# A change to a kernel

A Trainium2 kernel in raw Bass. Each change is traced through the code before it is run; then its result is given, and at the end why.

## The inputs

From the reference program:

~~~python
D_MODEL = 1024
BATCH = 1
SEQ = 1024
DEPTH = 1
DEC_BATCH = 8
DEC_SEQ = 16
PAST_LEN = 256
CHUNK = 64
MIX_WIDTH = D_MODEL
POOL_WIDTH = MIX_WIDTH // 2
POOL_GROUPS = 4
POOL_GROUP_DIM = POOL_WIDTH // POOL_GROUPS
POOL_WINDOWS = (2, 4, 8, 16)
POOL_HIST = max(POOL_WINDOWS) - 1
GMLP_WIDTH = MIX_WIDTH - POOL_WIDTH
GMLP_HEADS = 4
GMLP_HEAD_DIM = GMLP_WIDTH // GMLP_HEADS
GMLP_CHUNK = 128
PEER_HEADS = 8
PEER_NKEYS = 128
PEER_EXPERTS = PEER_NKEYS * PEER_NKEYS
PEER_TOPK = 16
PEER_DKEY = 256
PEER_DHALF = PEER_DKEY // 2
PEER_BLOCK = 256
N_MOD = 6
EPS = 1e-6
kernel_name = "hybrid_pool_gmlp_peer_stream_step"
_drawn_inputs = setup_inputs
def setup_inputs(seed: int = 0) -> dict:
    key = jax.random.key(seed)
    ks = jax.random.split(key, 24)
    f32 = jnp.float32
    nrm = lambda k, shape, s: (jax.random.normal(k, shape, f32) * s).astype(f32)
    D = D_MODEL
    return {
        "x_prompt": nrm(ks[0], (BATCH, SEQ, D), 1.0),
        "x_sample": nrm(ks[1], (DEC_BATCH, DEC_SEQ, D), 1.0),
        "cache_pool": nrm(ks[2], (DEPTH, DEC_BATCH, POOL_HIST, POOL_WIDTH), 1.0),
        "c_prompt": nrm(ks[3], (BATCH, D), 1.0),
        "c_sample": nrm(ks[4], (DEC_BATCH, D), 1.0),
        "w_ada": nrm(ks[5], (DEPTH, D, N_MOD * D), 0.5 * D ** -0.5),
        "b_ada": nrm(ks[6], (DEPTH, N_MOD * D), 0.01),
        "g_norm1": 1.0 + nrm(ks[7], (DEPTH, D), 0.02),
        "w_in": nrm(ks[8], (DEPTH, D, POOL_WIDTH + 2 * GMLP_WIDTH), D ** -0.5),
        "pool_w": nrm(ks[9], (DEPTH, POOL_GROUPS, POOL_GROUP_DIM, POOL_GROUP_DIM), POOL_GROUP_DIM ** -0.5),
        "pool_scale": 1.0 + nrm(ks[10], (DEPTH, POOL_WIDTH), 0.02),
        "gmlp_norm_g": 1.0 + nrm(ks[11], (DEPTH, GMLP_WIDTH), 0.02),
        "gmlp_ws": nrm(ks[12], (DEPTH, GMLP_HEADS, GMLP_CHUNK, GMLP_CHUNK), GMLP_CHUNK ** -0.5),
        "gmlp_bs": nrm(ks[13], (DEPTH, GMLP_HEADS, GMLP_CHUNK), 0.02),
        "w_out": nrm(ks[14], (DEPTH, MIX_WIDTH, D), MIX_WIDTH ** -0.5),
        "g_norm2": 1.0 + nrm(ks[15], (DEPTH, D), 0.02),
        "peer_wq": nrm(ks[16], (DEPTH, D, PEER_HEADS * PEER_DKEY), D ** -0.5),
        "peer_keys": nrm(ks[17], (DEPTH, PEER_HEADS, 2, PEER_NKEYS, PEER_DHALF), PEER_DHALF ** -0.5),
        "peer_u": nrm(ks[18], (DEPTH, PEER_EXPERTS, D), D ** -0.5),
        "peer_v": nrm(ks[19], (DEPTH, PEER_EXPERTS, D), PEER_HEADS ** -0.5),
        "g_final": 1.0 + nrm(ks[20], (D,), 0.02),
    }
def setup_inputs(seed=0):
    import zlib
    import numpy as np
    out = dict(_drawn_inputs(seed))
    spreads = {}
    factors = {'b_ada': 4.083,
     'g_norm1': 2.884,
     'pool_scale': 8.0,
     'gmlp_norm_g': 7.663,
     'gmlp_bs': 22.408,
     'g_norm2': 24.644,
     'g_final': 8.916}
    for name, (base, spread) in spreads.items():
        noise = np.random.default_rng([zlib.crc32(name.encode()), seed]).standard_normal(out[name].shape)
        drawn = base * np.exp(spread * noise) if base else spread * noise
        out[name] = __import__('jax').numpy.asarray(drawn.astype(out[name].dtype))
    for name, factor in factors.items():
        out[name] = (out[name] * factor).astype(out[name].dtype)
    return out
~~~

## The kernel

This version passes the check below. Parts that the changes do not touch are left out, as marked.

~~~python
import concourse.bass as bass
from concourse import mybir
from contextlib import ExitStack
F32 = mybir.dt.float32
F32R = mybir.dt.float32r
BF16 = mybir.dt.bfloat16
U32 = mybir.dt.uint32
ALU = mybir.AluOpType
ACT = mybir.ActivationFunctionType
AX = mybir.AxisListType
P = 128
D = 1024
KD = D // P
HALF = 512
PROMPT_TILES = 8
TILES = 9
PICKED = 4
DENSE = TILES - PICKED
STREAMS, STEP = 8, 16
HIST = 15
ZW = 1536
GROUPS = 4
HEADS = 8
TOPK = 16
NKEYS = 128
BLOCK = 64
BLOCKS = DENSE * P // BLOCK
BATCH = 8
NEG = -3.0e38
EPS = 1e-6
MODS = 6
SHIFT1, SCALE1, GATE1, SHIFT2, SCALE2, GATE2 = range(MODS)
SHARED = KD * ZW
# ... lines 34 to 36 left out
        self.eng, self.sem, self.base, self.n = eng, sem, 0, 0
    def loop(self, base):
        self.base, self.n = base, 0
# ... lines 40 to 47 left out
def sems(nc, stage, names):
    made = {n: nc.alloc_semaphore(name=f"{stage}_{n}") for n in names.split()}
    return type("Sems", (), made)
def input_weights(shared):
    return shared[:, :].rearrange("p (k n) -> p k n", k=KD)
def query_weights(shared, b):
# ... lines 54 to 62 stand in the diff
def sbuf(nc, ctx, name, shape, dtype=F32):
    return ctx.enter_context(nc.sbuf_tensor(name, shape, dtype))
def psum(nc, ctx, name, shape, dtype=F32):
    return ctx.enter_context(nc.psum_tensor(name, shape, dtype))
def modulation(nc, ctx, c_prompt, c_sample, w_ada, b_ada, g1, g2, ident_in, w_in, shared, mod_rows):
    S = sems(nc, "mod", "c_in ident bias norm_g silu cT_ps cT w0 w1 w2 rows_ps rows scaled stored w_in")
# ... lines 69 to 71 left out
    with ExitStack() as mem:
# ... lines 73 to 75 left out
        ident = sbuf(nc, mem, "ident_a", [P, P])
# ... lines 77 to 79 left out
        rows = sbuf(nc, mem, "mod_rows_sb", [NC, MODS, D])
# ... lines 81 to 86 left out
        def _(sp):
# ... lines 88 to 149 left out
        self.half = j + offset // 2
        self.s = offset % 2
        known = isinstance(j, int)
        self.first = known and self.n == 0
        self.last = self.sample = known and self.n == TILES - 1
# ... lines 155 to 159 left out
    S = sems(nc, "mix", "passed consts early mods_in mods_sample w_out_in x0 x1 r0 r1 ws_ps ws_sb wm bs_rep zero "
                             "sumsq mean rstd h_scaled h hT_ps hT z_ps zp zu zv v_squared v_summed vmean vrstd "
                             "v_scaled vn diff diffT pool pool_mixed gmlp_ps s_biased gmlp_mixed mix mix_read "
                             "x1_ready sumsq2 mean2 rstd2 h2_scaled h2 h2T_ps h2T x1_out0 x1_out1 h2_out h2T_out outs wq")
# ... lines 164 to 169 left out
        ident = sbuf(nc, mem, "ident_b", [P, P])
# ... lines 171 to 183 left out
        sumsq = sbuf(nc, mem, "sumsq", [P, 1])
        mean = sbuf(nc, mem, "mean", [P, 1])
        rstd = sbuf(nc, mem, "rstd", [P, 1])
# ... lines 187 to 192 left out
        uT = sbuf(nc, mem, "uT", [P, GROUPS, P])
# ... lines 194 to 588 left out
def routing(nc, ctx, wq, keys, u_table, v_table, ident_in, shared, h2_rows, h2T_tiles, gate_blocks, picks):
    S = sems(nc, "route", "passed consts wq experts_in iota h2 keys_ps keysT q_ps q qT_ps qT scores "
                               "scores_used shifted exp gate_ready keyed slotsT_ps slotsT left_hot left "
                               "right_hot right place_ps placed out0 out1 dve expert picked row_in used "
                               "u0 u1 u2 u3 u4 u5 u6 u7")
# ... lines 594 to 596 left out
    SUMS = NW + NARROW * 4
    with ExitStack() as mem:
# ... lines 599 to 601 left out
        ident = sbuf(nc, mem, "ident_c", [P, P])
# ... lines 603 to 611 left out
        pair = sbuf(nc, mem, "pair", [P, HEADS, TOPK])
# ... lines 613 to 633 left out
        stored = [S.out0, S.out1]
        ids, idsT, gatesT, acts = picks
        fetched = dense[0][:, :, :].rearrange("p (n i) j -> p n (i j)", n=8)
        token_row = dense[1][:, 0:D // BLOCK, :].rearrange("p i j -> p (i j)")
        row_loaded = [S.u0, S.u1, S.u2, S.u3, S.u4, S.u5, S.u6, S.u7]
        SLOTS = HEADS * TOPK
        BATCHES = P // BATCH
# ... lines 641 to 659 left out
        def _(sp):
# ... lines 661 to 670 left out
            def store(d):
                for half in range(2):
                    sp.wait_ge(S.placed, d * 32 + 2 + 16 * (half + 1))
                    sp.dma_start(gate_blocks[bass.ds(d * 2 + half, 1), :, :, :].rearrange("a p i j -> p (a i j)"),
                                 dense[half][:, :, :].rearrange("p i j -> p (i j)")).then_inc(stored[half], 16)
            for t in range(1, TILES - 1):
                load_h2(t)
            store(0)
# ... lines 679 to 686 stand in the diff
            for d in range(2, DENSE):
                store(d)
            sp.wait_ge(S.experts_in, (3 + DENSE) * 16)
            for half in range(2):
                sp.wait_ge(stored[half], DENSE * 16)
        @block.gpsimd
        def _(pool):
            pool.iota(iota_rank[:, :, :], pattern=[[1, TOPK], [0, TOPK]], base=0, channel_multiplier=0,
                      allow_small_or_imprecise_dtypes=True).then_inc(S.iota, 1)
            pool.iota(iota_keys[:, :, :], pattern=[[1, NKEYS], [0, BATCH]], base=0, channel_multiplier=0,
                      allow_small_or_imprecise_dtypes=True).then_inc(S.iota, 1)
            def fetch(slot):
                if slot >= 8:
                    pool.wait_ge(S.used, slot - 7)
                pool.indirect_dma_start(
                    out=fetched[:, slot % 8, :], out_offset=None, in_=u_table,
                    in_offset=bass.IndirectOffsetOnAxis(ap=ids[:, 0, slot:slot + 1], axis=0))\
# ... lines 704 to 723 left out
        def _(act):
# ... lines 725 to 788 left out
        def _(dve):
# ... lines 790 to 897 left out
            def expert_ids(t):
                dve.wait_ge(S.keyed, t + 1)
                nc.vector.scalar_tensor_tensor(out=slots[:, 0, :, :], in0=slots[:, 0, :, :], scalar=float(NKEYS),
                                               in1=slots[:, 1, :, :], op0=ALU.mult, op1=ALU.add).then_inc(S.expert, 1)
                dve.wait_ge(S.expert, t + 1)
                nc.vector.tensor_copy(ids[:, t, :], slots[:, 0, :, :].rearrange("p h k -> p (h k)"))\
                    .then_inc(S.picked, 1)
            def use(slot):
# ... lines 906 to 912 stand in the diff
                own.then(nc.vector.reciprocal(total[:, :], total[:, :]))
                nc.vector.tensor_tensor(slots[:, 2, :, :], soft[:, :, :],
                                        total[:, :].rearrange("p (h o) -> p h o", o=1)
                                        .to_broadcast([P, HEADS, TOPK]), ALU.mult).then_inc(S.gate_ready, 1)
# ... lines 917 to 953 left out
        def _(pe):
# ... lines 955 to 1029 left out
                product(0, b, range(2, KD))
                if b:
                    scores(0, b - 1)
# ... lines 1033 to 1044 stand in the diff
    TOKENS = DENSE * P
    GROUPS_A = 2
    GROUP = TOKENS // GROUPS_A
    OUTPUTS = 2 * DENSE
# ... lines 1049 to 1073 stand in the diff
        sumsq = sbuf(nc, mem, "sumsq_d", [P, TILES])
# ... lines 1075 to 1126 stand in the diff
                else:
                    dst = y_sample.rearrange("b t d -> (b t) d")
# ... lines 1129 to 1163 stand in the diff
                if n + 4 < TILES:
                    sp.wait_ge(S.summed, n + 1)
                    load_x1(n + 4)
                if n >= 2:
                    sp.wait_ge(S.final, n - 1)
                    store(FINAL[n - 2])
            for n in (TILES - 2, TILES - 1):
                sp.wait_ge(S.final, n + 1)
                store(FINAL[n])
            sp.wait_ge(S.stored, TILES * 16)
# ... lines 1174 to 1212 stand in the diff
            for n in range(TILES + 1):
                if n < TILES:
                    t = FINAL[n]
                    if t >= PICKED:
                        pool.wait_ge(S.y_free, RING + (PAIRS - 1) * OUTPUTS + (t - PICKED) * 2 + 2)
                    elif t == PICKED - 1:
                        pool.wait_ge(S.sums, PICKED * 2)
# ... lines 1220 to 1227 left out
        def _(act):
            def split_h(t):
                nc.scalar.activation(h_hi[:, :, t * P:(t + 1) * P], h_raw[t].rearrange("p (k t) -> p k t", k=KD),
                                     ACT.Copy).then_inc(S.h_hi, 1)
            def uT(e, s):
                act.wait_ge(S.uT_ps, e + 2)
                wait(act, S.act_ps, e * GROUPS_A - GROUPS_A)
                for n in range(2):
# ... lines 1236 to 1277 stand in the diff
                    .then_inc(S.uT_hi, 1)
            for t in range(DENSE):
                split_h(t)
            pairs(act, pair)
            take_sums(PICKED - 1)
# ... lines 1283 to 1289 left out
        def _(dve):
            dve.sem_inc(S.y_free, RING)
            def uT(e, s):
                for n in range(2):
                    dve.wait_ge(S.uT_hi, e * 2 + n + 1)
                    part = slice(n * 4, n * 4 + 4)
                    nc.vector.tensor_tensor(uT_lo[s][:, part, :], uT_ps[:, part, :], uT_hi[s][:, part, :].bitcast(F32),
# ... lines 1297 to 1377 stand in the diff
                pair(c)
            def add_x1(n):
                t = FINAL[n]
                dve.wait_ge(S.weighted, n + 1)
                dve.wait_ge((S.x1_0, S.x1_1, S.x1_2, S.x1_3)[n % 4], n // 4 * 16 + 16)
                nc.vector.tensor_tensor(total(t), total(t), x1[n % 4], ALU.add).then_inc(S.summed, 1)
# ... lines 1384 to 1387 left out
            def normed(n):
# ... lines 1389 to 1392 left out
                nc.vector.scalar_tensor_tensor(out=total(t), in0=total(t), scalar=rstd[:, n:n + 1], in1=g_last,
                                               op0=ALU.mult, op1=ALU.mult).then_inc(S.final, 1)
            def finish(n):
                if 1 <= n <= TILES:
                    add_x1(n - 1)
                if 2 <= n <= TILES + 1:
# ... lines 1399 to 1474 stand in the diff
        mod_rows = nc.dram_tensor("mod_rows", (1 + STREAMS, MODS, D), F32, kind="Internal").ap()
        x1_rows = nc.dram_tensor("x1_rows", (TILES, P, D), F32, kind="Internal").ap()
        h2T_tiles = nc.dram_tensor("h2T_tiles", (TILES, P, D), F32, kind="Internal").ap()
        h2_rows = nc.dram_tensor("h2_rows", (TILES, P, D), F32, kind="Internal").ap()
        sums_rows = nc.dram_tensor("sums_rows", (PICKED, P, D), F32, kind="Internal").ap()
        gate_blocks = nc.dram_tensor("gate_blocks", (BLOCKS, P, NKEYS, BLOCK), F32, kind="Internal").ap()
        shared = ctx.enter_context(nc.sbuf_tensor("shared", [P, SHARED], F32))
        with nc.cleanup_on_exit():
            modulation(nc, ctx, a["c_prompt"], a["c_sample"], a["w_ada"][0], a["b_ada"][0], a["g_norm1"][0],
                       a["g_norm2"][0], a["identity"], a["w_in"][0], shared, mod_rows)
            mixing(nc, ctx, a["x_prompt"], a["x_sample"], a["cache_pool"], a["pool_w"][0],
                   a["pool_scale"][0], a["gmlp_norm_g"][0], a["gmlp_ws"][0], a["gmlp_bs"][0], a["w_out"][0],
# ... lines 1487 to 1493 stand in the diff
                h2_rows, sums_rows, gate_blocks, picks, y_prompt, y_sample)
_INS = ['x_prompt', 'x_sample', 'cache_pool', 'c_prompt', 'c_sample', 'w_ada', 'b_ada', 'g_norm1', 'w_in', 'pool_w',
        'pool_scale', 'gmlp_norm_g', 'gmlp_ws', 'gmlp_bs', 'w_out', 'g_norm2', 'peer_wq', 'peer_keys', 'peer_u',
# ... lines 1497 to 1532 left out
~~~

## The check

Each version is built for the chip and then run in the instruction-level simulator with its race detector on. The run must end, and the outputs must be finite and agree with the reference within bounds. A version can fail by a data race, a semaphore race, a deadlock, NaN or inf, wrong values, a read of memory that it has not written, or a refusal by the build. The simulator fills memory that was never written with NaN and refuses most reads of bytes that still belong to an earlier tile. The race detector takes semaphore waits and drains, with what follows from them, as order. Queue order serves between TensorE's matmuls and transposes, except in the row-tile case below; on another engine it does not order a compute instruction's write after an earlier compute instruction's read, whatever the distance. It also counts as data races, when nothing orders them, two engines on one PSUM bank and 32-partition quadrant, reads included; two matmuls from different row tiles of one tiling mode into one bank and quadrant; and two Pool instructions in which different Q7 cores both read or both write the same 16 partitions, the cores being counted from each operand's start partition. A wait on an engine's compute instruction covers its earlier compute instructions. Most reads of SBUF or PSUM bytes last written under another tensor's name are refused, padding included.

## Change 1, to the kernel above

~~~diff
--- before.py
+++ after.py
@@ -54,9 +54,9 @@
     return shared[:, b * KD * HALF:(b + 1) * KD * HALF].rearrange("p (k n) -> p k n", k=KD)
 def expert_memory(shared):
     ff = shared[:, 0:DENSE * D].rearrange("p (t d) -> p t d", t=DENSE)
-    u0, u1, v = (shared[:, (DENSE + n) * D:(DENSE + n + 1) * D] for n in range(3))
+    u0, u1, row = (shared[:, (DENSE + n) * D:(DENSE + n + 1) * D] for n in range(3))
     rows = [shared[:, (DENSE + 3 + n) * D:(DENSE + 4 + n) * D] for n in range(4)]
-    return ff, [u0, u1], v, rows
+    return ff, [u0, u1], row, rows
 def wait(eng, sem, value):
     if not isinstance(value, int) or value > 0:
         eng.wait_ge(sem, value)
@@ -679,8 +679,8 @@
             load_h2(TILES - 1)
             store(1)
             sp.wait_ge(S.q_ps, TILES * 4)
-            ff, u, v, rows = expert_memory(shared)
-            for dst, src in ((u[0], u_table[0:P, :]), (u[1], u_table[P:2 * P, :]), (v, v_table[0:P, :])):
+            ff, u, row, rows = expert_memory(shared)
+            for dst, src in ((u[0], u_table[0:P, :]), (u[1], u_table[P:2 * P, :]), (row, h2_rows[1, :, :])):
                 sp.dma_start(dst, src).then_inc(S.experts_in, 16)
             for d in range(DENSE):
                 sp.dma_start(ff[:, d, :], h2T_tiles[PICKED + d, :, :]).then_inc(S.experts_in, 16)
@@ -906,7 +906,7 @@
                 dve.wait_ge(row_loaded[slot % 8], slot // 8 * 16 + 16)
                 nc.vector.tensor_tensor_reduce(out=fetched[:, slot % 8, :], in0=fetched[:, slot % 8, :], in1=token_row,
                                                scale=1.0, scalar=0.0, op0=ALU.mult, op1=ALU.add,
-                                               accum_out=acts[:, 0, slot:slot + 1]).then_inc(S.used, 1)
+                                               accum_out=acts[:, slot:slot + 1]).then_inc(S.used, 1)
             def softmax(t):
                 dve.wait_ge(S.exp, t + 1)
                 own.then(nc.vector.tensor_reduce(total[:, :], soft[:, :, :], AX.X, ALU.add))
@@ -1033,12 +1033,19 @@
             turn(0, 3)
             scores(0, 3)
             periods(pe, period)
+def whole_and_rest(nc, mem, name, width):
+    names = [[f"{name}_{{}}{j}{s}" for s in range(2)] for j in range(2)]
+    with ExitStack() as again:
+        whole = [[sbuf(nc, again, n.format("all"), [P, width])[:, :] for n in row] for row in names]
+    rest = [[sbuf(nc, mem, n.format("lo"), [P, width], F32R)[:, :] for n in row] for row in names]
+    return whole, rest
 def experts(nc, ctx, u_table, v_table, g_final, ident_in, shared, mod_rows, x1_rows, h2_rows, sums_rows, gate_blocks,
             picks, y_prompt, y_sample):
-    S = sems(nc, "exp", "passed consts zero h_hi h_lo u0 u1 gates vld uT_ps uT_hi uT_lo act_ps gelu "
-                             "m m_hi m_lo v_hi v_lo y_ps y_free g_last gate2_0 gate2_1 x1_0 x1_1 x1_2 x1_3 weighted summed "
-                             "sumsq mean rstd final stored eye_in eye row_in row0 row1 row2 row3 used kept quad0 quad1 "
-                             "turned slot_act mT spread mixed sums sums_out sums0 sums1 sums2")
+    S = sems(nc, "exp", "passed consts zero h_hi h_lo u0 u1 gates0 gates1 v0 v1 uT_ps uT_hi uT_lo act_ps gelu "
+                             "m m_hi m_lo v_hi0 v_hi1 v_lo0 v_lo1 y_ps y_free g_last gate2_0 gate2_1 "
+                             "x1_0 x1_1 x1_2 x1_3 weighted summed "
+                             "sumsq mean rstd final stored column row_in row0 row1 row2 row3 used quad0 quad1 "
+                             "turned slot_act mT spread0 spread1 mixed0 mixed1 sums sums_out sums0 sums1 sums2")
     EXPERTS = NKEYS * NKEYS
     EB = EXPERTS // P
     PAIRS = EB // 2
@@ -1049,25 +1056,22 @@
     RING = 2
     SEGMENT = PAIRS // PICKED
     PER_PAIR = P // SEGMENT
+    DOTS = (PICKED - 1) * P
     with ExitStack() as mem:
-        ff, u, v, rows = expert_memory(shared)
+        ff, u, token_row, rows = expert_memory(shared)
         ids, idsT, gatesT, acts = picks
         ident = sbuf(nc, mem, "ident_d", [P, P])
         h_hi = sbuf(nc, mem, "h_hi", [P, KD, TOKENS], F32R)
         h_lo = sbuf(nc, mem, "h_lo", [P, KD, TOKENS], F32R)
         uT_hi = [sbuf(nc, mem, f"uT_hi{s}", [P, KD, P], F32R) for s in range(2)]
         uT_lo = [sbuf(nc, mem, f"uT_lo{s}", [P, KD, P], F32R) for s in range(2)]
-        gates = sbuf(nc, mem, "gates", [P, BLOCKS, 2, BLOCK])
-        g = sbuf(nc, mem, "g", [P, TOKENS])
-        m_hi = [sbuf(nc, mem, f"m_hi{s}", [P, TOKENS], F32R) for s in range(3)]
-        m_lo = [sbuf(nc, mem, f"m_lo{s}", [P, TOKENS], F32R) for s in range(3)]
-        v_hi = [sbuf(nc, mem, f"v_hi{s}", [P, D], F32R) for s in range(3)]
-        v_lo = [sbuf(nc, mem, f"v_lo{s}", [P, D], F32R) for s in range(3)]
-        token_row = sbuf(nc, mem, "token_row", [P, D])
-        quads = [[sbuf(nc, mem, f"quad{g}{q}", [P, D]) for q in range(4)] for g in range(2)]
-        sums = sbuf(nc, mem, "sums", [P, D])
-        eye = sbuf(nc, mem, "eye", [P, 32, 32], BF16)
-        slot_act = sbuf(nc, mem, "slot_act", [P, P])
+        gates = [sbuf(nc, mem, f"gates{s}", [P, BLOCKS, 2, BLOCK]) for s in range(2)]
+        m_hi = [[sbuf(nc, mem, f"m_hi{j}{s}", [P, TOKENS], F32R)[:, :] for s in range(2)] for j in range(2)]
+        v_hi = [[sbuf(nc, mem, f"v_hi{j}{s}", [P, D], F32R)[:, :] for s in range(2)] for j in range(2)]
+        m_all, m_lo = whole_and_rest(nc, mem, "m", TOKENS)
+        v_all, v_lo = whole_and_rest(nc, mem, "v", D)
+        quads = [[sbuf(nc, mem, f"quad{g}{q}", [P, D])[:, :] for q in range(4)] for g in range(2)]
+        column = sbuf(nc, mem, "column", [P, 32])
         mT = sbuf(nc, mem, "mT", [P, P])
         spread = sbuf(nc, mem, "spread", [P, 2, 4, 32])
         power = sbuf(nc, mem, "power_d", [P, 1])
@@ -1075,52 +1079,54 @@
         mean = sbuf(nc, mem, "mean_d", [P, TILES])
         rstd = sbuf(nc, mem, "rstd_d", [P, TILES])
         h_raw = [ff[:, t, :] for t in range(DENSE)]
+        sums = quads[1][0]
         x1 = [u[0], u[1], rows[0], rows[1]]
         g_last = rows[2]
-        gate2 = [v, rows[3]]
+        gate2 = [token_row, rows[3]]
         squares = uT_hi[1][:, :, :].rearrange("p k t -> p (k t)")
         FINAL = [*range(PICKED - 1), *range(PICKED, TILES), PICKED - 1]
         def total(t):
             if t >= PICKED:
                 return ff[:, t - PICKED, :]
-            return sums[:, :] if t == PICKED - 1 else quads[0][t][:, :]
+            return sums if t == PICKED - 1 else quads[0][t]
+        u_loaded = [S.u0, S.u1]
+        v_loaded = [S.v0, S.v1]
+        gates_loaded = [S.gates0, S.gates1]
         sums_in = [S.sums0, S.sums1, S.sums2]
         row_loaded = [S.row0, S.row1, S.row2, S.row3]
         quad_loaded = [S.quad0, S.quad1]
+        v_hi_done, v_lo_done = [S.v_hi0, S.v_hi1], [S.v_lo0, S.v_lo1]
+        spread_done = [S.spread0, S.spread1]
+        mixed = [S.mixed0, S.mixed1]
         uT_ps = psum(nc, mem, "uT_ps", [P, KD, P])
         a_ps = [psum(nc, mem, f"a_ps{n}", [P, HALF]) for n in range(GROUPS_A)]
         y_ps = [psum(nc, mem, f"y_ps{n}", [P, HALF]) for n in range(RING)]
         picked_ps = [psum(nc, mem, f"picked_ps{n}", [P, HALF]) for n in range(2)]
         block = mem.enter_context(nc.Block())
-        def buffer(j, parity):
-            return 2 if j else parity
         def pairs(eng, pair):
             for s in range(PICKED):
                 pair(s * SEGMENT, 0, opens=s)
-                with eng.Fori(0, SEGMENT // 2 - 1) as i:
+                looped = SEGMENT // 2 - 1 - int(s == PICKED - 1)
+                with eng.Fori(0, looped) as i:
                     pair(i * 2 + (s * SEGMENT + 1), 1)
                     pair(i * 2 + (s * SEGMENT + 2), 0)
-                pair(s * SEGMENT + SEGMENT - 1, 1)
+                for c in range(looped * 2 + 1, SEGMENT):
+                    pair(s * SEGMENT + c, c % 2)
         @block.sync
         def _(sp):
-            for loaded in (S.u0, S.u1, S.vld):
+            for loaded in (S.u0, S.u1, S.row_in):
                 sp.sem_inc(loaded, 16)
             sp.dma_start(ident[:, :], ident_in).then_inc(S.consts, 16)
-            sp.dma_start(sums[:, :].rearrange("p (c k) -> p c k", c=32),
-                         ident_in[0:32, 0:32].partition_broadcast(P)).then_inc(S.eye_in, 16)
-            sp.dma_start(token_row[:, :], h2_rows[1, :, :]).then_inc(S.row_in, 16)
-            u_loaded = [S.u0, S.u1]
             def load_u(e, s):
                 wait(sp, S.uT_ps, e)
                 sp.dma_start(u[s], u_table[bass.ds(e * P, P), :]).then_inc(u_loaded[s], 16)
-            def load_v(e):
-                wait(sp, S.v_lo, e)
-                sp.dma_start(v, v_table[bass.ds(e * P, P), :]).then_inc(S.vld, 16)
-            def load_gates(c):
-                wait(sp, S.m, c * 2 * GROUPS_A)
-                sp.dma_start(gates[:, :, :, :],
+            def load_v(c, parity, j):
+                sp.dma_start(v_all[j][parity], v_table[bass.ds((c * 2 + j) * P, P), :])\
+                    .then_inc(v_loaded[j], 16)
+            def load_gates(c, parity):
+                sp.dma_start(gates[parity][:, :, :, :],
                              gate_blocks[:, :, bass.ds(c * 2, 2), :].rearrange("n p i j -> p n (i j)"))\
-                    .then_inc(S.gates, 16)
+                    .then_inc(gates_loaded[parity], 16)
             def store(t):
                 if t < PROMPT_TILES:
                     dst = y_prompt[0, t * P:(t + 1) * P, :]
@@ -1129,35 +1135,41 @@
                 sp.dma_start(dst, total(t)).then_inc(S.stored, 16)
             def pair(c, parity, opens=None):
                 last = isinstance(c, int) and c == PAIRS - 1
-                if not (isinstance(c, int) and c == 0):
-                    load_u(c * 2 + 1, 1)
-                    load_v(c * 2)
                 if opens is not None and 1 <= opens < PICKED - 1:
                     sp.wait_ge(S.used, opens * P)
-                    sp.dma_start(token_row[:, :], h2_rows[opens + 1, :, :]).then_inc(S.row_in, 16)
+                    sp.dma_start(token_row, h2_rows[opens + 1, :, :]).then_inc(S.row_in, 16)
                 if not last:
-                    load_u(c * 2 + 2, 0)
-                load_v(c * 2 + 1)
+                    load_u(c * 2 + 3, 1)
                 if opens:
                     sp.wait_ge(S.sums, opens * 2)
-                    sp.dma_start(sums_rows[opens - 1, :, :], sums[:, :]).then_inc(S.sums_out, 16)
+                    sp.dma_start(sums_rows[opens - 1, :, :], sums).then_inc(S.sums_out, 16)
                 if not last:
-                    load_gates(c + 1)
-            load_gates(0)
+                    wait(sp, S.m, c * 2 * GROUPS_A)
+                    load_gates(c + 1, 1 - parity)
+                if not (isinstance(c, int) and c >= PAIRS - 2):
+                    load_u(c * 2 + 4, 0)
+                if not last:
+                    wait(sp, S.y_ps, c * OUTPUTS)
+                    for j in range(2):
+                        load_v(c + 1, 1 - parity, j)
+            for j in range(2):
+                load_v(0, 0, j)
+            load_gates(0, 0)
             pairs(sp, pair)
             def load_x1(n):
                 sp.dma_start(x1[n % 4], x1_rows[FINAL[n], :, :]).then_inc(x1_loaded[n % 4], 16)
             x1_loaded = [S.x1_0, S.x1_1, S.x1_2, S.x1_3]
+            sp.wait_ge(S.used, DOTS)
             sp.dma_start(g_last, g_final.partition_broadcast(P)).then_inc(S.g_last, 16)
+            sp.dma_start(gate2[0], mod_rows[0, GATE2, :].partition_broadcast(P)).then_inc(S.gate2_0, 16)
             for b in range(STREAMS):
                 sp.dma_start(gate2[1][b * STEP:(b + 1) * STEP, :], mod_rows[1 + b, GATE2, :].partition_broadcast(STEP))\
                     .then_inc(S.gate2_1, 16)
             sp.wait_ge(S.uT_ps, EB + 1)
             for n in range(4):
                 load_x1(n)
-            sp.wait_ge(S.v_lo, EB)
-            sp.dma_start(gate2[0], mod_rows[0, GATE2, :].partition_broadcast(P)).then_inc(S.gate2_0, 16)
-            sp.wait_ge(S.mixed, PAIRS * 2)
+            sp.wait_ge(S.mixed0, PAIRS)
+            sp.wait_ge(S.sums_out, 16 * (PICKED - 1))
             for t in range(PICKED - 1):
                 sp.dma_start(total(t), sums_rows[t, :, :]).then_inc(sums_in[t], 16)
             for n in range(TILES):
@@ -1174,39 +1186,49 @@
         @block.gpsimd
         def _(pool):
             pool.memset(power[:, :], -0.5).then_inc(S.zero, 1)
-            def split_v(c, j):
-                e = c * 2 + j
-                b = buffer(j, c % 2)
-                pool.wait_ge(S.v_hi, e + 1)
-                nc.gpsimd.tensor_tensor(v_lo[b][:, :], v, v_hi[b][:, :].bitcast(F32), ALU.subtract).then_inc(S.v_lo, 1)
-            def fetch_u(t, slot):
-                n = (t - 1) * P + slot
+            pool.iota(column[:, :], pattern=[[1, 32]], base=0, channel_multiplier=0,
+                      allow_small_or_imprecise_dtypes=True).then_inc(S.column, 1)
+            def split_v(c):
+                pool.wait_ge(S.v_hi1, c + 1)
+                nc.gpsimd.tensor_tensor(v_lo[1][c % 2], v_all[1][c % 2], v_hi[1][c % 2].bitcast(F32),
+                                        ALU.subtract).then_inc(S.v_lo1, 1)
+            def fetch_u(n):
+                if n >= DOTS:
+                    return
                 if n >= 4:
                     pool.wait_ge(S.used, n - 3)
+                t, slot = n // P + 1, n % P
                 pool.indirect_dma_start(
                     out=rows[n % 4], out_offset=None, in_=u_table,
                     in_offset=bass.IndirectOffsetOnAxis(ap=ids[:, t, slot:slot + 1], axis=0))\
                     .then_inc(row_loaded[n % 4], 16)
-            def fetch_quad(c, half):
-                t, at = c // SEGMENT, c % SEGMENT * 2 + half
-                if c:
-                    pool.wait_ge(S.mixed, (c - 1) * 2 + half + 1)
-                for q in range(4):
-                    token = q * 32 + at
-                    pool.indirect_dma_start(
-                        out=quads[half][q][:, :], out_offset=None, in_=v_table,
-                        in_offset=bass.IndirectOffsetOnAxis(ap=idsT[:, t, token:token + 1], axis=0))\
-                        .then_inc(quad_loaded[half], 16)
+            def fetch_v(c, half, q):
+                t, token = c // SEGMENT, q * 32 + c % SEGMENT * 2 + half
+                if c and half == 1 and q == 0:
+                    pool.wait_ge(S.sums_out, t * 16) if t else None
+                pool.indirect_dma_start(
+                    out=quads[half][q], out_offset=None, in_=v_table,
+                    in_offset=bass.IndirectOffsetOnAxis(ap=idsT[:, t, token:token + 1], axis=0))\
+                    .then_inc(quad_loaded[half], 16)
+            def fetch_half(c, half, n):
+                if c and c < PAIRS:
+                    pool.wait_ge(mixed[half], c)
+                for step, q in enumerate((1, 2, None, 3, None, None, 0, None)):
+                    if q is None:
+                        fetch_u(n)
+                        n += 1
+                    elif c < PAIRS:
+                        fetch_v(c, half, q)
+            for n in range(4):
+                fetch_u(n)
+            for q in (1, 2, 3, 0):
+                fetch_v(0, 0, q)
             pool.wait_ge(S.h_lo, DENSE)
             pool.memset(ff[:, :, :], 0.0).then_inc(S.zero, 1)
             for c in range(PAIRS):
-                t, at = c // SEGMENT + 1, c % SEGMENT * PER_PAIR
-                for half in range(2):
-                    if t < PICKED:
-                        for n in range(PER_PAIR // 2):
-                            fetch_u(t, at + half * (PER_PAIR // 2) + n)
-                    fetch_quad(c, half)
-                    split_v(c, half)
+                fetch_half(c, 1, c * PER_PAIR + 4)
+                fetch_half(c + 1, 0, c * PER_PAIR + 8)
+                split_v(c)
             pool.wait_ge(S.gate2_0, 16)
             pool.wait_ge(S.gate2_1, 16 * STREAMS)
             pool.wait_ge(S.zero, 2)
@@ -1236,42 +1258,39 @@
                     nc.scalar.activation(uT_hi[s][:, n * 4:n * 4 + 4, :], uT_ps[:, n * 4:n * 4 + 4, :], ACT.Copy)\
                         .then_inc(S.uT_hi, 1)
             def split_v(c, parity, j):
-                e = c * 2 + j
-                act.wait_ge(S.vld, e * 16 + 16)
-                if j:
-                    wait(act, S.y_ps, c * OUTPUTS)
-                nc.scalar.activation(v_hi[buffer(j, parity)][:, :], v, ACT.Copy).then_inc(S.v_hi, 1)
-            def weigh(c, parity, j):
-                e = c * 2 + j
-                wait(act, S.m_lo, e * GROUPS_A)
-                for n in range(GROUPS_A):
-                    act.wait_ge(S.act_ps, e * GROUPS_A + n + 1)
-                    nc.scalar.activation(g[:, n * GROUP:(n + 1) * GROUP], a_ps[n][:, 0:GROUP], ACT.Gelu)\
-                        .then_inc(S.gelu, 1)
-                act.wait_ge(S.m, e * GROUPS_A + GROUPS_A)
-                nc.scalar.activation(m_hi[buffer(j, parity)][:, :], g[:, :], ACT.Copy).then_inc(S.m_hi, 1)
+                act.wait_ge(v_loaded[j], c * 16 + 16)
+                nc.scalar.activation(v_hi[j][parity], v_all[j][parity], ACT.Copy).then_inc(v_hi_done[j], 1)
+            def gelu(c, parity, j, n):
+                act.wait_ge(S.act_ps, (c * 2 + j) * GROUPS_A + n + 1)
+                nc.scalar.activation(m_all[j][parity][:, n * GROUP:(n + 1) * GROUP], a_ps[n][:, 0:GROUP],
+                                     ACT.Gelu).then_inc(S.gelu, 1)
+            def round_m(c, parity, j):
+                act.wait_ge(S.m, (c * 2 + j) * GROUPS_A + GROUPS_A)
+                nc.scalar.activation(m_hi[j][parity], m_all[j][parity], ACT.Copy).then_inc(S.m_hi, 1)
             def take_sums(t):
-                act.wait_ge(S.mixed, (t + 1) * SEGMENT * 2)
-                wait(act, S.sums_out, t * 16)
-                if t == 0:
-                    act.wait_ge(S.eye, 1)
+                act.wait_ge(S.mixed1, (t + 1) * SEGMENT)
                 for n in range(2):
                     nc.scalar.activation(sums[:, n * HALF:(n + 1) * HALF], picked_ps[n][:, :], ACT.Copy)\
                         .then_inc(S.sums, 1)
             def pair(c, parity, opens=None):
-                uT(c * 2 + 1, 1)
                 if opens:
                     take_sums(opens - 1)
-                split_v(c, parity, 0)
-                weigh(c, parity, 0)
+                uT(c * 2 + 1, 1)
+                if not (isinstance(c, int) and c <= 1):
+                    act.wait_ge(S.y_ps, (c - 1) * OUTPUTS)
+                gelu(c, parity, 0, 0)
                 if opens is not None:
                     act.wait_ge(S.turned, opens + 1)
-                    wait(act, S.mT, opens)
-                    nc.scalar.activation(slot_act[:, :], picked_ps[0][:, 0:P], ACT.Gelu).then_inc(S.slot_act, 1)
+                    nc.scalar.activation(mT[:, :], picked_ps[0][:, 0:P], ACT.Gelu).then_inc(S.slot_act, 1)
+                gelu(c, parity, 0, 1)
+                round_m(c, parity, 0)
                 if not (isinstance(c, int) and c == PAIRS - 1):
                     uT(c * 2 + 2, 0)
+                split_v(c, parity, 0)
+                gelu(c, parity, 1, 0)
                 split_v(c, parity, 1)
-                weigh(c, parity, 1)
+                gelu(c, parity, 1, 1)
+                round_m(c, parity, 1)
             act.wait_ge(S.uT_ps, 2)
             for n in range(2):
                 nc.scalar.activation(uT_hi[0][:, n * 4:n * 4 + 4, :], uT_ps[:, n * 4:n * 4 + 4, :], ACT.Copy)\
@@ -1297,81 +1316,103 @@
                                             ALU.subtract).then_inc(S.uT_lo, 1)
             def weigh(c, j, n):
                 dve.wait_ge(S.gelu, (c * 2 + j) * GROUPS_A + n + 1)
-                dve.wait_ge(S.gates, c * 16 + 16)
-                part = g[:, n * GROUP:(n + 1) * GROUP].rearrange("p (n j) -> p n j", j=BLOCK)
+                dve.wait_ge(gates_loaded[c % 2], c // 2 * 16 + 16)
+                part = m_all[j][c % 2][:, n * GROUP:(n + 1) * GROUP]\
+                    .rearrange("p (n j) -> p n j", j=BLOCK)
                 per = GROUP // BLOCK
-                nc.vector.tensor_tensor(part, part, gates[:, n * per:(n + 1) * per, j, :], ALU.mult).then_inc(S.m, 1)
-            def rest(c, j, n):
-                b = buffer(j, c % 2)
+                nc.vector.tensor_tensor(part, part, gates[c % 2][:, n * per:(n + 1) * per, j, :], ALU.mult)\
+                    .then_inc(S.m, 1)
+            def rest(c, j):
                 dve.wait_ge(S.m_hi, c * 2 + j + 1)
-                part = slice(n * GROUP, (n + 1) * GROUP)
-                nc.vector.tensor_tensor(m_lo[b][:, part], g[:, part], m_hi[b][:, part].bitcast(F32), ALU.subtract)\
-                    .then_inc(S.m_lo, 1)
-            def collect(c, between):
-                for n in range(OUTPUTS):
-                    dve.wait_ge(S.y_ps, c * OUTPUTS + n + 1)
-                    part = ff[:, n // 2, (n % 2) * HALF:(n % 2 + 1) * HALF]
-                    nc.vector.tensor_tensor(part, part, y_ps[n % RING][:, :], ALU.add).then_inc(S.y_free, 1)
-                    if n in between:
-                        between[n]()
+                nc.vector.tensor_tensor(m_lo[j][c % 2], m_all[j][c % 2], m_hi[j][c % 2].bitcast(F32),
+                                        ALU.subtract).then_inc(S.m_lo, 1)
+            def split_v(c):
+                dve.wait_ge(S.v_hi0, c + 1)
+                nc.vector.tensor_tensor(v_lo[0][c % 2], v_all[0][c % 2], v_hi[0][c % 2].bitcast(F32),
+                                        ALU.subtract).then_inc(S.v_lo0, 1)
+            def collect(c, n):
+                if c < 0:
+                    return
+                dve.wait_ge(S.y_ps, c * OUTPUTS + n + 1)
+                part = ff[:, n // 2, (n % 2) * HALF:(n % 2 + 1) * HALF]
+                nc.vector.tensor_tensor(part, part, y_ps[n % RING][:, :], ALU.add).then_inc(S.y_free, 1)
             def use(c, k):
-                t, slot = c // SEGMENT + 1, c % SEGMENT * PER_PAIR + k
-                n = (t - 1) * P + slot
+                n = c * PER_PAIR + k
+                if n >= DOTS:
+                    return
+                t, slot = n // P + 1, n % P
                 if slot == 0:
                     dve.wait_ge(S.row_in, t * 16)
+                    dve.wait_ge(S.turned, t)
                 dve.wait_ge(row_loaded[n % 4], n // 4 * 16 + 16)
-                nc.vector.tensor_tensor_reduce(out=rows[n % 4], in0=rows[n % 4], in1=token_row[:, :],
+                nc.vector.tensor_tensor_reduce(out=rows[n % 4], in0=rows[n % 4], in1=token_row,
                                                scale=1.0, scalar=0.0, op0=ALU.mult, op1=ALU.add,
-                                               accum_out=acts[:, t, slot:slot + 1]).then_inc(S.used, 1)
-            def spread_pair(c):
-                t, at = c // SEGMENT, c % SEGMENT * 2
-                if at == 0:
-                    dve.wait_ge(S.slot_act, t + 1)
-                    nc.vector.tensor_tensor(mT[:, :], slot_act[:, :], gatesT[:, t, :], ALU.mult).then_inc(S.mT, 1)
-                    dve.wait_ge(S.mT, t + 1)
+                                               accum_out=acts[:, slot:slot + 1]).then_inc(S.used, 1)
+            def weigh_slots(t):
+                dve.wait_ge(S.slot_act, t + 1)
+                nc.vector.tensor_tensor(mT[:, :], mT[:, :], gatesT[:, t, :], ALU.mult).then_inc(S.mT, 1)
+                dve.wait_ge(S.mT, t + 1)
+            def spread_half(c, half):
+                if c >= PAIRS:
+                    return
+                at = c % SEGMENT * 2 + half
                 if c:
-                    dve.wait_ge(S.mixed, c * 2)
-                nc.vector.tensor_tensor(
-                    spread[:, :, :, :],
-                    mT[:, :].rearrange("p (q c) -> p c q", q=4)[:, at:at + 2, :]
-                    .rearrange("p c (q o) -> p c q o", o=1).to_broadcast([P, 2, 4, 32]),
-                    eye[:, at:at + 2, :].rearrange("p c (o k) -> p c o k", o=1).to_broadcast([P, 2, 4, 32]), ALU.mult)\
-                    .then_inc(S.spread, 1)
+                    dve.wait_ge(mixed[half], c)
+                nc.vector.scalar_tensor_tensor(
+                    out=spread[:, half, :, :],
+                    in0=column[:, :].rearrange("p (o k) -> p o k", o=1).to_broadcast([P, 4, 32]), scalar=float(at),
+                    in1=mT[:, :].rearrange("p (q c) -> p q c", q=4)[:, :, at:at + 1].to_broadcast([P, 4, 32]),
+                    op0=ALU.is_equal, op1=ALU.mult).then_inc(spread_done[half], 1)
             def pair(c):
+                opens, closes = c % SEGMENT == 0, (c + 1) % SEGMENT == 0
                 uT(c * 2 + 1, 1)
-                fetches = c // SEGMENT < PICKED - 1
-                early = 5 if c % SEGMENT else 0
-                if fetches:
-                    for k in range(early):
-                        use(c, k)
-                steps = {}
-                for n in range(GROUPS_A):
-                    steps[1 + n * 2] = lambda n=n: weigh(c, 0, n)
-                    steps[6 + n * 2] = lambda n=n: rest(c, 0, n)
-                if c:
-                    collect(c - 1, steps)
+                if not opens:
+                    use(c, 0)
+                    use(c, 1)
+                weigh(c, 0, 0)
+                collect(c - 1, 0)
+                collect(c - 1, 1)
+                if opens:
+                    weigh_slots(c // SEGMENT)
+                    spread_half(c, 0)
                 else:
-                    for n in sorted(steps):
-                        steps[n]()
+                    use(c, 2)
+                spread_half(c, 1)
+                weigh(c, 0, 1)
+                collect(c - 1, 2)
+                collect(c - 1, 3)
+                rest(c, 0)
+                use(c, 0 if opens else 3)
+                collect(c - 1, 4)
+                if opens:
+                    use(c, 1)
+                collect(c - 1, 5)
                 if c + 1 < PAIRS:
                     uT(c * 2 + 2, 0)
-                if fetches:
-                    for k in range(early, PER_PAIR):
-                        use(c, k)
-                spread_pair(c)
-                for n in range(GROUPS_A):
-                    weigh(c, 1, n)
-                for n in range(GROUPS_A):
-                    rest(c, 1, n)
+                if opens:
+                    use(c, 2)
+                    use(c, 3)
+                use(c, 4)
+                weigh(c, 1, 0)
+                collect(c - 1, 6)
+                use(c, 5)
+                collect(c - 1, 7)
+                split_v(c)
+                use(c, 6)
+                weigh(c, 1, 1)
+                collect(c - 1, 8)
+                collect(c - 1, 9)
+                use(c, 7)
+                rest(c, 1)
+                if not closes:
+                    spread_half(c + 1, 0)
             uT(0, 0)
             for t in range(DENSE):
                 dve.wait_ge(S.h_hi, t + 1)
                 tok = slice(t * P, (t + 1) * P)
                 nc.vector.tensor_tensor(h_lo[:, :, tok], h_raw[t].rearrange("p (k t) -> p k t", k=KD),
                                         h_hi[:, :, tok].bitcast(F32), ALU.subtract).then_inc(S.h_lo, 1)
-            dve.wait_ge(S.eye_in, 16)
-            nc.vector.tensor_copy(eye[:, :, :], sums[:, :].rearrange("p (c k) -> p c k", c=32)).then_inc(S.eye, 1)
-            dve.wait_ge(S.eye, 1)
+            dve.wait_ge(S.column, 1)
             for c in range(PAIRS):
                 if c == 1:
                     dve.wait_ge(S.zero, 2)
@@ -1399,76 +1440,88 @@
                     mean_of(n - 2)
                 if 3 <= n:
                     normed(n - 3)
-            collect(PAIRS - 1, {at: lambda n=n: finish(n) for n, at in enumerate((1, 2, 3, 4, 6, 8))})
+            steps = {1: 0, 2: 1, 3: 2, 4: 3, 6: 4, 8: 5}
+            for n in range(OUTPUTS):
+                collect(PAIRS - 1, n)
+                if n in steps:
+                    finish(steps[n])
             for n in range(6, TILES + 3):
                 finish(n)
         @block.tensor
         def _(pe):
             pe.sem_inc(S.uT_ps, 1)
             pe.wait_ge(S.consts, 16)
-            u_loaded = [S.u0, S.u1]
             def transpose_u(e, c, s):
                 pe.wait_ge(u_loaded[s], c * 16 + 16)
                 wait(pe, S.uT_lo, e * 2)
                 for k in range(KD):
                     last = nc.tensor.transpose(uT_ps[:, k, :], u[s][:, k * P:(k + 1) * P], ident[:, :])
                 last.then_inc(S.uT_ps, 1)
-            def first_product(e, s):
-                pe.wait_ge(S.uT_lo, e * 2 + 2)
-                for n in range(GROUPS_A):
-                    if isinstance(e, int) and e == 0:
-                        pe.wait_ge(S.h_lo, (3, DENSE)[n])
-                    wait(pe, S.gelu, e * GROUPS_A - (GROUPS_A - 1) + n)
-                    tok = slice(n * GROUP, (n + 1) * GROUP)
-                    for k in range(KD):
-                        for m, (lhs, rhs) in enumerate(((uT_lo, h_hi), (uT_hi, h_lo), (uT_hi, h_hi))):
-                            last = nc.tensor.matmul(a_ps[n][:, 0:GROUP], lhs[s][:, k, :], rhs[:, k, tok],
-                                                    start=k == 0 and m == 0, stop=k == KD - 1 and m == 2)
-                    last.then_inc(S.act_ps, 1)
-            def second_product(c, parity):
-                pe.wait_ge(S.m_lo, c * (2 * GROUPS_A) + 2 * GROUPS_A)
-                pe.wait_ge(S.v_lo, c * 2 + 2)
-                for n in range(OUTPUTS):
+            def first_product(e, s, n):
+                if n == 0:
+                    pe.wait_ge(S.uT_lo, e * 2 + 2)
+                if isinstance(e, int) and e == 0:
+                    pe.wait_ge(S.h_lo, (3, DENSE)[n])
+                wait(pe, S.gelu, e * GROUPS_A - (GROUPS_A - 1) + n)
+                tok = slice(n * GROUP, (n + 1) * GROUP)
+                for k in range(KD):
+                    for m, (lhs, rhs) in enumerate(((uT_lo, h_hi), (uT_hi, h_lo), (uT_hi, h_hi))):
+                        last = nc.tensor.matmul(a_ps[n][:, 0:GROUP], lhs[s][:, k, :], rhs[:, k, tok],
+                                                start=k == 0 and m == 0, stop=k == KD - 1 and m == 2)
+                last.then_inc(S.act_ps, 1)
+            def second_product(c, parity, outputs):
+                if isinstance(c, int) and c < 0:
+                    return
+                if outputs.start == 0:
+                    pe.wait_ge(S.m_lo, c * 2 + 2)
+                    pe.wait_ge(S.v_lo0, c + 1)
+                    pe.wait_ge(S.v_lo1, c + 1)
+                for n in outputs:
                     tok = slice(n // 2 * P, (n // 2 + 1) * P)
                     col = slice((n % 2) * HALF, (n % 2 + 1) * HALF)
                     pe.wait_ge(S.y_free, c * OUTPUTS + n + 1)
                     for j in range(2):
-                        b = buffer(j, parity)
                         for m, (lhs, rhs) in enumerate(((m_lo, v_hi), (m_hi, v_lo), (m_hi, v_hi))):
-                            last = nc.tensor.matmul(y_ps[n % RING][:, :], lhs[b][:, tok], rhs[b][:, col],
+                            last = nc.tensor.matmul(y_ps[n % RING][:, :], lhs[j][parity][:, tok],
+                                                    rhs[j][parity][:, col],
                                                     start=j == 0 and m == 0, stop=j == 1 and m == 2)
                     last.then_inc(S.y_ps, 1)
             def turn_acts(t):
                 if t:
                     pe.wait_ge(S.used, t * P)
                     pe.wait_ge(S.sums, t * 2)
-                nc.tensor.transpose(picked_ps[0][:, 0:P], acts[:, t, :], ident[:, :]).then_inc(S.turned, 1)
-            def mix_picked(c, opens, closes):
-                pe.wait_ge(S.spread, c + 1)
-                for half in range(2):
-                    pe.wait_ge(quad_loaded[half], c * 64 + 64)
-                    for n in range(2):
-                        for q in range(4):
-                            last = nc.tensor.matmul(picked_ps[n][q * 32:(q + 1) * 32, :], spread[:, half, q, :],
-                                                    quads[half][q][:, n * HALF:(n + 1) * HALF],
-                                                    start=opens and half == 0, stop=closes and half == 1)
-                    last.then_inc(S.mixed, 1)
+                nc.tensor.transpose(picked_ps[0][:, 0:P], acts[:, :], ident[:, :]).then_inc(S.turned, 1)
+            def mix_picked(c, half, opens, closes):
+                pe.wait_ge(spread_done[half], c + 1)
+                pe.wait_ge(quad_loaded[half], c * 64 + 64)
+                for n in range(2):
+                    for q in range(4):
+                        last = nc.tensor.matmul(picked_ps[n][q * 32:(q + 1) * 32, :], spread[:, half, q, :],
+                                                quads[half][q][:, n * HALF:(n + 1) * HALF],
+                                                start=opens and half == 0, stop=closes and half == 1)
+                last.then_inc(mixed[half], 1)
             def pair(c, parity, opens=None):
-                first = isinstance(c, int) and c == 0
                 final = isinstance(c, int) and c == PAIRS - 1
+                flags = (opens is not None, isinstance(c, int) and c % SEGMENT == SEGMENT - 1)
                 transpose_u(c * 2 + 1, c, 1)
-                first_product(c * 2, 0)
-                if not first:
-                    second_product(c - 1, 1 - parity)
+                first_product(c * 2, 0, 0)
+                second_product(c - 1, 1 - parity, range(0, 2))
                 if opens is not None:
                     turn_acts(opens)
+                first_product(c * 2, 0, 1)
+                second_product(c - 1, 1 - parity, range(2, 4))
+                mix_picked(c, 0, *flags)
+                second_product(c - 1, 1 - parity, range(4, 6))
                 if not final:
                     transpose_u(c * 2 + 2, c + 1, 0)
-                first_product(c * 2 + 1, 1)
-                mix_picked(c, opens is not None, isinstance(c, int) and opens is None)
+                first_product(c * 2 + 1, 1, 0)
+                second_product(c - 1, 1 - parity, range(6, 8))
+                first_product(c * 2 + 1, 1, 1)
+                second_product(c - 1, 1 - parity, range(8, 10))
+                mix_picked(c, 1, *flags)
             transpose_u(0, 0, 0)
             pairs(pe, pair)
-            second_product(PAIRS - 1, 1)
+            second_product(PAIRS - 1, 1, range(OUTPUTS))
 def program(nc, a, outs):
     y_prompt, y_sample, pool_prompt_out, pool_sample_out, v_sample_out = outs
     with ExitStack() as ctx:
@@ -1487,7 +1540,7 @@
                    a["peer_wq"][0], a["identity"], a["bands"], shared, mod_rows, x1_rows, h2_rows, h2T_tiles,
                    pool_prompt_out, pool_sample_out, v_sample_out)
         picks = (sbuf(nc, ctx, "ids", [P, PICKED, P], U32), sbuf(nc, ctx, "idsT", [P, PICKED, P], U32),
-                 sbuf(nc, ctx, "gatesT", [P, PICKED, P]), sbuf(nc, ctx, "acts", [P, PICKED, P]))
+                 sbuf(nc, ctx, "gatesT", [P, PICKED, P]), sbuf(nc, ctx, "acts", [P, P]))
         routing(nc, ctx, a["peer_wq"][0], a["peer_keys"][0], a["peer_u"][0], a["peer_v"][0], a["identity"], shared,
                 h2_rows, h2T_tiles, gate_blocks, picks)
         experts(nc, ctx, a["peer_u"][0], a["peer_v"][0], a["g_final"], a["identity"], shared, mod_rows, x1_rows,
~~~

### Trace

1. The hunks, in order.
- `expert_memory`: the third slice of `shared` becomes `row`.
- Routing SP: that slice now loads `h2_rows[1]`.
- Routing `use`: `acts` loses its tile axis.
- `whole_and_rest`: freed "all" tensors, then "lo" tensors in F32R over the same space.
- Semaphores: `vld` becomes `v0 v1`, `gates` becomes `gates0 gates1`; `v_hi`, `v_lo`, `spread` and `mixed` are split in two; `column` is new, `eye` and `kept` go.
- Buffers: two gates, m and v sets indexed `[j][parity]`; `sums` is `quads[1][0]`; `mT` absorbs `slot_act`.
- `pairs`: the last segment peels two more trips.
- SP: new load order and waits.
- Pool: `column` iota, `split_v` for j=1 only, interleaved fetches.
- ACT: Gelu into `m_all`, v rounding after `uT`.
- DVE: `rest`, `split_v`, `spread_half`, a finer pair schedule.
- PE: products in slices, `mix_picked` per half.
- `program`: `acts` is `[P, P]`.

2. Space, in bytes per partition. `shared` 49152, picks 6656, ident 512, h 40960, uT 16384, gates 10240, m_hi 10240, v_hi 16384, m 10240, v 16384, quads 32768, column, mT and spread 1664, small columns about 224. The sum is 211808 against about 208 KiB, so about 1 KiB remains.

3. Does the alias read bytes under a wrong name? `rest` reads `m_all` and writes `m_lo` in place, element on element. PE reads only `m_lo`. The two Gelu calls of the next trip on the same buffer rewrite all 640 columns of that `m_all`: 2*320. For v, the DMA writes the whole `v_all`, then the subtraction writes `v_lo`. Equal sizes in the same order give equal addresses. Each read follows a write of its own name.

4. Is m reused too early? For c=2, ACT waits `S.y_ps >= (c - 1) * OUTPUTS` = 10, so product 0 is over before Gelu writes parity 0. For c=0 and 1 the buffers are fresh. The same wait covers `m_hi` and `v_hi`, which ACT writes later in that trip.

5. Gates. `load_gates(c + 1, 1 - parity)` waits `S.m >= 4c`. At c=1 that is 4, all `weigh` of pair 0, and they had waited on `gates_loaded[0] >= 16`. The next DMA on `gates0` therefore starts after the previous one was observed. Bytes and count are both ordered.

6. u. `load_u(3, 1)` waits `uT_ps >= 3`; the count opens at 1, so transposes 0 and 1 are done. The one of block 1 waited `u_loaded[1] >= 16`. Again the earlier increment on that semaphore has been observed.

7. v: is the same true there? The semaphore is chosen by j, not by parity: `.then_inc(v_loaded[j], 16)`. SP runs `load_v(0, 0, 0)`, `load_v(0, 0, 1)`, `load_gates(0, 0)`, then pair 0. There `load_u(3, 1)` waits `uT_ps` 3, the wait on `S.m` is for 0 and is skipped by `wait`, `load_u(4, 0)` waits `uT_ps` 4, the wait on `S.y_ps` is for 0 and is skipped, and `load_v(1, 1, j)` goes out on the same `v0` and `v1`.
Does `uT_ps` 4 imply that the first v loads landed? It needs `transpose_u(2, 1, 0)` on PE. Before it come both parts of `first_product(0, 0, n)` (uT_lo, h_lo), `turn_acts(0)` and `mix_picked(0, 0)` (spread0, quad0). Its own wait is `uT_lo >= 4`. DVE reaches these through Gelu, gates and `slot_act`; ACT through `gelu` and the slot Gelu. ACT's first wait on v, `act.wait_ge(v_loaded[j], c * 16 + 16)`, stands after `uT(2, 0)`, whose input is transpose 2 itself. Pool's quads for half 0 precede its `split_v(0)`. No wait on the path names `v0` or `v1`.
So two DMAs of +16 each go out on `v0`, and no wait on `v0` itself stands between them. The same holds on `v1`, with no wait on `v1` itself.

8. Does one SP queue make the earlier DMA finish first? The Trainium skill, on why a DMA increments its semaphore by 16, says that two DMAs in flight on one semaphore can let a wait pass before the earlier has landed, and asks for one semaphore per in-flight slot. It also states that completion is not FIFO per issuing engine. The count on one v semaphore can thus be filled partly by the next block's load where nothing orders the two.

9. A middle trip, c=5. `load_v(6, 1 - parity, j)` waits `y_ps >= 50`. Output 9 of product 4 needs `y_free` 50, which is `collect(4, 7)`. DVE has before it `weigh(5, 1, 0)`, needing Gelu count 23, and ACT issues that after `split_v(5, parity, 0)`. For j=0 that trip is ordered. For j=1, ACT's `split_v(5, parity, 1)` comes after that Gelu, and no wait before `collect(4, 7)` needs it. So `v1` stays exposed in such a trip.

10. Remaining places. Does `sums` in `quads[1][0]` clash? `take_sums(0)` waits `mixed1 >= 16`, and `fetch_v(16, 1, 0)` waits `sums_out >= 16`; ordered. `mT` overwritten by ACT at pair 16: `turned` 2 follows `used` 128, and `use(15, 7)` is after the last `spread_half` of segment 0. `acts`: slot 0 of tile t waits `turned >= t`. `token_row` for tile 2 loads after `used` 128, and DVE waits `row_in` 32. `rows` and `token_row` receive the last constants only after `used` 384.

11. Could pair 16 deadlock? Pool's `fetch_u(132)` needs `used` 129, from `use(16, 0)`, which needs `turned` 2 and `row_in` 32. PE reaches `turn_acts(1)` after `sums` 2, given by ACT at the head of its pair, which needs only `mixed1` 16. The chain runs forward. Operand check: `scalar_tensor_tensor` takes `column` and `mT`, both SBUF from partition 0, and DVE waits `S.column` first.

12. Weighing. Memory order holds in the places traced. The v semaphores do not: `load_v(c + 1, 1 - parity, 1)` increments `v_loaded[1]` with no order against ACT's wait for `c * 16 + 16`. This is in the program on every schedule and met in the first pair. A stale read of `v_all` would be its consequence, so a data race is the second candidate. The forecast is a semaphore race.

Verdict before the run: it fails with a semaphore race (chance of passing: 9 in 100).

### Result

The version deadlocked.

~~~text
DeadlockException: Deadlock detected!
simulate(): machine quiescent with 13 timeline(s) still parked — deadlock:
  Core 0: PE waits for SP, SP waits for PE.
  The program has branches, so an instruction said to be still to come may never run.
  Core 0: PE is stuck at I-15660 (EventSemaphore, just before kernel.py:1458): exp_u0 (Sem146) is 16 and must be >= 32. SP I-6673 (DMACopy, kernel.py:1122) would add 16, but SP is stuck at it; 15 more instructions would add to it.
  Core 0: SP is stuck at I-6673 (DMACopy, kernel.py:1122): exp_uT_ps (Sem152) is 3 and must be >= 4. PE I-15668 (Matmult, kernel.py:1458) would add 1, but comes 8 instructions after I-15660, where PE is stuck; 33 more instructions would add to it.
  Core 0
~~~

## Trying a fix

PE's line says `exp_u0` is 16 and must reach 32: that is `transpose_u(c * 2 + 2, c + 1, 0)` at c=0, for block 2. SP's line says `exp_uT_ps` is 3 and must reach 4: `load_u(c * 2 + 4, 0)` for block 4, which needs transpose 2. The message is cut after that. Routing supplies blocks 0 and 1, and pair 0 loads 3 and 4; moving the loads ahead with `load_u(c * 2 + 4, 0)` left block 2 with no load. A repair can supply it once, on `u0`, before the pairs. Loading it inside pair 0 would add a branch. Step 9's uncovered v increment is independent of this; SP should observe each v load before issuing the next on its semaphore. The u and gates loads already have such order.

~~~diff
--- before.py
+++ after.py
@@ -1152,8 +1152,10 @@
                     wait(sp, S.y_ps, c * OUTPUTS)
                     for j in range(2):
+                        sp.wait_ge(v_loaded[j], c * 16 + 16)
                         load_v(c + 1, 1 - parity, j)
             for j in range(2):
                 load_v(0, 0, j)
             load_gates(0, 0)
+            load_u(2, 0)
             pairs(sp, pair)
             def load_x1(n):
~~~

`load_u(2, 0)` waits `uT_ps` 2, reached by transpose 0, and raises `u0` to 32, so transpose 2 and then `load_u(4, 0)` can go. The wait for `c * 16 + 16` counts only v loads SP has already issued, so it closes no cycle, and every later increment is ordered after the counted ones. No space or semaphore is added. The risk is a fault in the aliased m and v buffers or in the finer schedule, which the early deadlock hid. Chance of passing: 80 in 100.

The patched version passed the check.

The run confirms that `load_u(2, 0)` ends the deadlock; the patched version was not run on a chip. It cures the fault. The v wait was not tested alone, so its need is not proven; it orders more than needed, giving up two v loads in flight on `v1`, where a semaphore per buffer would keep them. The try's "would add a branch" is false: pair 0 has a Python integer `c`, tested while building.

## Why change 1 failed

The rule is the code's own: a wait whose only increments stand behind it cannot end. Before the change, `load_u(c * 2 + 2, 0)` stood in every pair but the last, so each pair's load fed its own later transpose. A chip would hang as well; the Trainium skill on debugging hangs names unsatisfiable semaphore waits as a usual cause.

The trace in hindsight. Step 7 failed. It followed `transpose_u(2, 1, 0)` and wrote "Its own wait is `uT_lo >= 4`", leaving out the line above it, `pe.wait_ge(u_loaded[s], c * 16 + 16)`, here 32. Step 6 checked only `load_u(3, 1)`. Listing SP's blocks, 3, 4, 5, 6 and on, against PE's 0, 1, 2, 3 would have shown 2 missing.

Step 7 therefore assumed that `load_v(1, 1, j)` goes out in pair 0; SP stops at `load_u(4, 0)` before it. Step 12's "on every schedule and met in the first pair" is false for this version, and step 9's trip is never reached.

The shared `v1` remains a sound objection to the lines once block 2 is loaded: in a middle trip such as c=5 the next increment is ordered neither after ACT's wait nor after the increment which that wait counts. No run had block 2 without the v repair. In the patched version SP waits for `v_loaded[j]` at `c * 16 + 16` before the next v load, so each later increment is ordered after the counted ones.

To carry over. When a change moves prefetching further ahead, list the block numbers that the loader issues, with its opening loads, against those that the consumer waits for, and check at the first trips that each count has an increment not standing behind that same wait.
